# A change to a kernel

A Trainium2 kernel in Tile. Each change is traced through the code before it is run; then its result is given, and at the end why.

## The inputs

From the reference program:

~~~python
D_MODEL = 1024
BATCH = 1
SEQ = 256
DEPTH = 1
CHUNK = 64
Q_BLOCK = 128
HEAD_DIM = 64
D_MIX = D_MODEL
SB_HEADS = 8
SB_WIDTH = SB_HEADS * HEAD_DIM
RW_WIDTH = D_MIX - SB_WIDTH
RW_HEADS = RW_WIDTH // HEAD_DIM
DECAY_LORA = 64
AAA_LORA = 64
GATE_LORA = 128
RW_PROJ = 3 * RW_WIDTH + DECAY_LORA + AAA_LORA + GATE_LORA
PROJ_WIDTH = 3 * SB_WIDTH + RW_PROJ
D_FF = 2816
FFN_HALF = 0.5
RMS_EPS = 1e-6
LNX_EPS = 64e-5
GRID_W = 64
CTX_LEN = 256
A_HEADS = 8
A_KV_HEADS = 2
A_GROUPS = A_HEADS // A_KV_HEADS
B_HEADS = 8
B_KV_HEADS = 2
B_GROUPS = B_HEADS // B_KV_HEADS
WINDOW = 128
BLOCK = 128
ROPE_THETA = 10000.0
CONV_WIDTH = 3
LN_EPS = 1e-5
QK_EPS = 1e-6
N_MOD = 6
DEEPNORM_ALPHA = (2.0 * DEPTH) ** 0.25
DEEPNORM_BETA = (8.0 * DEPTH) ** -0.25
OFF_QA = 0
OFF_KA = OFF_QA + A_HEADS * HEAD_DIM
OFF_VA = OFF_KA + A_KV_HEADS * HEAD_DIM
OFF_QB = OFF_VA + A_KV_HEADS * HEAD_DIM
OFF_KB = OFF_QB + B_HEADS * HEAD_DIM
OFF_VB = OFF_KB + B_KV_HEADS * HEAD_DIM
def setup_inputs(seed=0):
    out = dict(first_inputs(seed))
    for name, value in second_inputs(seed + 1).items():
        if name != "x":
            out[name + "_2"] = value
    return out
def setup_inputs(seed=0):
    import zlib
    import numpy as np
    out = dict(_drawn_inputs(seed))
    spreads = {}
    factors = {'sb_q_norm': 4.313,
     'sb_k_norm': 4.529,
     'rw_w2': 6.397,
     'rw_a0': 4.218,
     'rw_k_k': 5.569,
     'rw_k_a': 3.489,
     'rw_ln_w': 4.018,
     'rw_ln_b': 8.0,
     'norm_ffn2': 3.541,
     'ctx_2': 8.0,
     'c_ctx_2': 5.106,
     'b_mod_2': 6.092,
     'b_in_2': 8.0,
     'attn_sink_2': 8.0,
     'q_norm_g_2': 8.0,
     'k_norm_g_2': 8.0,
     'w_branch_b_2': 3.617,
     'ln1_b_2': 2.872,
     'conv_b_2': 8.0,
     'ln2_b_2': 2.851}
    for name, (base, spread) in spreads.items():
        noise = np.random.default_rng([zlib.crc32(name.encode()), seed]).standard_normal(out[name].shape)
        drawn = base * np.exp(spread * noise) if base else spread * noise
        out[name] = jnp.asarray(drawn.astype(out[name].dtype))
    for name, factor in factors.items():
        out[name] = (out[name] * factor).astype(out[name].dtype)
    return out
~~~

## The kernel

This version passes the check below. Parts that the changes do not touch are left out, as marked.

~~~python
import math
from contextlib import ExitStack
import numpy as np
import concourse.bass as bass
import concourse.tile as tile
from concourse import mybir
F32 = mybir.dt.float32
F32R = mybir.dt.float32r
I32 = mybir.dt.int32
AF = mybir.ActivationFunctionType
ALU = mybir.AluOpType
AX = mybir.AxisListType
D = 1024
DFF = 2816
T = 256
RMS_EPS = 1e-6
# ... lines 17 to 20 left out
class Stream:
    def __init__(self, e, ahead=3, dma_ahead=6):
        self.e, self.ahead, self.dma_ahead = e, ahead, dma_ahead
        self.src, self.raw, self.parts = [], {}, {}
        self.nd = self.ns = 0
        self.pool = set()
    def add(self, ap, kt, cols, use=None):
        self.src.append((ap, kt, cols, use))
        return len(self.src) - 1
    def stage(self):
        self.pool |= set(range(len(self.src), len(self.src) + NPOOL))
    def load(self, i):
        e, nc = self.e, self.e.nc
        while self.nd < len(self.src) and self.nd <= i + self.dma_ahead:
            ap, kt, cols, _ = self.src[self.nd]
# ... lines 36 to 39 left out
    def prefetch(self, i):
        e, nc = self.e, self.e.nc
        self.load(i)
        while self.ns < len(self.src) and self.ns <= i + self.ahead:
            ap, kt, cols, use = self.src[self.ns]
            raw = self.raw.pop(self.ns)
            if use is not None:
# ... lines 47 to 62 left out
def kblock(w, k0, kt, c0, cols):
    return w[k0 * 128:(k0 + kt) * 128, c0:c0 + cols].rearrange("(k p) f -> p k f", p=128)
# ... lines 65 to 68 left out
def rsqrt(e, v, shape, tag, bufs=None):
    nc = e.nc
    if shape[1] == 1:
        vh = e.small.tile(shape, F32, tag=tag + "h", name="rs_h")
        nc.vector.tensor_scalar(vh, v, -0.5, None, op0=ALU.mult)
    s = e.small.tile(shape, I32, tag=tag + "i", name="rs_i", bufs=bufs)
    nc.vector.tensor_scalar(s, v.bitcast(I32), 1, None, op0=ALU.logical_shift_right)
    y = e.small.tile(shape, F32, tag=tag + "y", name="rs_y", bufs=bufs and 2)
    nc.vector.tensor_scalar(y.bitcast(I32), s, -1.0, float(0x5F3759DF), op0=ALU.mult, op1=ALU.add)
    for _ in range(3):
        t = e.small.tile(shape, F32, tag=tag + "t", name="rs_t", bufs=bufs)
        if shape[1] == 1:
            nc.vector.scalar_tensor_tensor(t, y, vh, y, op0=ALU.mult, op1=ALU.mult)
        else:
            nc.vector.tensor_tensor(t, y, y, op=ALU.mult)
            nc.vector.scalar_tensor_tensor(t, t, -0.5, v, op0=ALU.mult, op1=ALU.mult)
        y2 = e.small.tile(shape, F32, tag=tag + "y", name="rs_y", bufs=bufs and 2)
# ... lines 86 to 116 stand in the diff
FF_W = 256
def ff_blocks(e, wg, wu, wd, c_u=0, extra=lambda m: None):
    s = e.stream
    plan = []
    s.stage()
    n = DFF // FF_W
    for m in range(n):
        c = m * FF_W
        g = [s.add(kblock(wg, k, 4, c, FF_W), 4, FF_W) for k in (0, 4)]
        u = [s.add(kblock(wu, k, 4, c_u + c, FF_W), 4, FF_W) for k in (0, 4)]
        cd = {0: (), n - 1: (c - FF_W, c)}.get(m, (c - FF_W,))
        plan.append((g, u, [s.add(kblock(wd, o // 128 + j, 1, 0, D), 1, D) for o in cd for j in range(FF_W // 128)]))
        extra(m)
    return plan
def ffn(e, p, plan, xh, xl, prep, act, done, hook=lambda group: None):
# ... lines 132 to 134 left out
    hs = []
    for gi, (g, u, d) in enumerate(plan):
        hh = p.tile([128, nj, T], F32R, tag="hh", name="hh", bufs=3)
        hl = p.tile([128, nj, T], F32R, tag="hl", name="hl", bufs=3)
        if gi == 0:
            tok = token_first(e, lambda: p.tile([128, FF_W], F32, tag="tok", name="tok"), g, xh, xl, prep)
        ps = [e.psw.tile([128, 2, T], F32, tag="wk", name="ps_gu") for _ in range(nj)]
        for n, bl in enumerate((g, u)):
            if gi == 0 and n == 0:
                continue
            for kb in range(2):
                wh, wl = s.get(bl[kb])
                for k in range(4):
                    for j in range(nj):
                        js = slice(j * 128, (j + 1) * 128)
                        mm3(nc, ps[j][:, n, :], wh[:, k, js], wl[:, k, js],
                            xh[kb][:, k, :], xl[kb][:, k, :], kb + k == 0, kb == 1 and k == 3)
        if gi == 0:
            y = [[e.psa.tile([128, 512], F32, tag="acc", name="y") for _ in range(2)] for _ in range(2)]
# ... lines 154 to 158 left out
        hs += [(hh[:, j, :], hl[:, j, :]) for j in range(nj)]
        last = gi == len(plan) - 1
        if d:
# ... lines 162 to 167 left out
            for j, i, half in order:
                if db[j] is None:
                    db[j] = s.get(d[j])
                wh, wl = db[j]
                fs, ts = slice(half * 512, (half + 1) * 512), slice(i * 128, (i + 1) * 128)
                mm3x(nc, y[i][half], hs[j][0][:, ts], hs[j][1][:, ts], wh[:, 0, fs], wl[:, 0, fs],
# ... lines 174 to 176 left out
            hs = hs[nj:]
        hook(gi)
def token_first(e, tmp, g, xh, xl, prep):
    nc = e.nc
    tok, parts = [], []
    for i in range(2):
        prep(i)
        ps = e.psa.tile([128, FF_W], F32, tag="acc", name="ps_tok")
        ts = slice(i * 128, (i + 1) * 128)
        for kb in range(2):
            if i == 0:
                parts.append(e.stream.get(g[kb]))
            wh, wl = parts[kb]
            for k in range(4):
                mm3x(nc, ps, xh[kb][:, k, ts], xl[kb][:, k, ts], wh[:, k, :], wl[:, k, :],
# ... lines 192 to 196 left out
def mm3x(nc, out, xh, xl, wh, wl, start, stop):
    nc.tensor.matmul(out, xh, wh, start=start, stop=False)
    nc.tensor.matmul(out, xh, wl, start=False, stop=False)
    nc.tensor.matmul(out, xl, wh, start=False, stop=stop)
# ... lines 201 to 210 left out
def make_env(ctx, tc):
# ... lines 212 to 214 left out
    e.small = ctx.enter_context(tc.tile_pool(name="small", bufs=3))
    e.wraw = ctx.enter_context(tc.tile_pool(name="wraw", bufs=WR))
    e.wsp = ctx.enter_context(tc.tile_pool(name="wsp", bufs=WS))
    e.dram = ctx.enter_context(tc.tile_pool(name="dram", bufs=1, space=bass.MemoryType.DRAM))
    e.xp = ctx.enter_context(tc.tile_pool(name="xp", bufs=1))
    e.psa = ctx.enter_context(tc.tile_pool(name="psa", bufs=4, space=bass.MemoryType.PSUM))
    e.psw = ctx.enter_context(tc.tile_pool(name="psw", bufs=4, space=bass.MemoryType.PSUM))
    e.stream = Stream(e)
    return e
def bcast_row(e, pool, row, tag, n=D):
# ... lines 225 to 241 stand in the diff
NB = 21
WB = 2
WIDTH = 3
HS_ = 1
SIDE = 0.7
NPOOL = 4
SIDE2 = 0.9
NT2 = 5
WR = 4
# ... lines 251 to 260 left out
def mix_blocks(e, w_in, w_out):
    s = e.stream
    pl = {}
# ... lines 264 to 266 left out
    pl["wag"] = [s.add(kblock(w_in, k, 4, 3072, 256), 4, 256) for k in (0, 4)]
    pl["rk"] = cols(2048)
    pl["rr"] = cols(1536)
    pl["rv"] = cols(2560)
    pl["q"] = cols(0)
    pl["k"] = cols(512)
    pl["v"] = cols(1024)
    pl["out"] = [s.add(kblock(w_out, k, 1, 0, D), 1, D) for k in range(8)]
    return pl
def proj_tok(e, bl, ps, src):
    kt = 8 // len(bl)
    for b, blk in enumerate(bl):
        wh, wl = e.stream.get(blk)
        for out, (xh, xl, i) in zip(ps, src):
            ts = slice(i * 128, (i + 1) * 128)
            for k in range(b * kt, (b + 1) * kt):
                mm3x(e.nc, out, xh[k // 4][:, k % 4, ts], xl[k // 4][:, k % 4, ts], wh[:, k % kt, :], wl[:, k % kt, :],
                     k == 0, k == 7)
            yield 3 * kt
def proj_feat(e, bl, xh, xl, n, done):
    kt = 8 // len(bl)
    ps = [e.psw.tile([128, T], F32, tag="wk", name="ps_f") for _ in range(n)]
    for b, blk in enumerate(bl):
        wh, wl = e.stream.get(blk)
        for j in range(n):
            js = slice(j * 128, (j + 1) * 128)
            for k in range(b * kt, (b + 1) * kt):
                mm3(e.nc, ps[j], wh[:, k % kt, js], wl[:, k % kt, js], xh[k // 4][:, k % 4, :], xl[k // 4][:, k % 4, :],
# ... lines 295 to 298 left out
def vec_columns(e, a):
# ... lines 300 to 313 left out
    ps = e.psw.tile([128, 32], F32, tag="wk", name="ps_v")
# ... lines 315 to 322 left out
def mix_consts(e, p, a):
# ... lines 324 to 332 left out
    run(vec)
# ... lines 334 to 340 left out
def mix_stage(e, p, x, sts, a, pl, consts):
# ... lines 342 to 344 left out
    def A(name):
        return p.tile([128, 1024], F32, tag="A", name=name, bufs=NA)
    def B(name, n=4):
        return p.tile([128, n, 512 // n], F32, tag="B", name=name, bufs=NB)
    def big(ap, b):
        return ap.rearrange("p (b n) -> p b n", b=b)
    xh, xl = split_tiles(p, "xh", "A", NA), split_tiles(p, "xl", "A", NA)
    early = A("early")
    w2, a2, selT = early[0:65, 0:512], early[64:128, 512:1024], early[0:8, 512:1024]
    for t, src in ((w2[0:64, :], a["rw_w2"][0]), (w2[64:65, :], a["rw_w0"][0:1, :]), (a2, a["rw_a2"][0]), (selT, a["sel"])):
        nc.sync.dma_start(t, src)
# ... lines 356 to 362 stand in the diff
        with e.tc.high_priority(HS_):
            nc.scalar.activation(dst, ps, AF.Copy, scale=e.omu[:, vc:vc + 1])
            nc.vector.scalar_tensor_tensor(dst[:, 1:T], ps[:, 0:T - 1], e.vec[:, V_MU + vc:V_MU + vc + 1], dst[:, 1:T],
                                           op0=ALU.mult, op1=ALU.add)
    def rw_cols(key, n, vc, dst):
        run(proj_feat(e, pl[key], xh, xl, n, lambda j, ps: shifted(ps, vc + j, dst[:, j, :])))
    def sb_cols(key):
        pss = [e.psw.tile([128, 512], F32, tag="wk", name="ps_qk") for _ in range(2)]
        yield from proj_tok(e, pl[key], pss, [(xh, xl, 0), (xh, xl, 1)])
        v = e.small.tile([128, 16], F32, tag="v16", name="v16")
        for i, ps in enumerate(pss):
            t1 = B("t1", 1)[:, 0, :]
            nc.scalar.square(t1, ps)
            nc.vector.reduce_sum(v[:, 8 * i:8 * i + 8], t1.rearrange("p (h d) -> p h d", h=8), axis=AX.X)
        nc.vector.tensor_scalar(v, v, 1.0 / 64, RMS_EPS, op0=ALU.mult, op1=ALU.add)
        rs = rsqrt(e, v, [128, 16], "r16")
        qn = []
        for i, ps in enumerate(pss):
            qn.append(B("qn", 1)[:, 0, :])
            nc.vector.tensor_tensor(qn[i].rearrange("p (h d) -> p h d", h=8), ps.rearrange("p (h d) -> p h d", h=8),
                                    rs[:, 8 * i:8 * i + 8].unsqueeze(2).to_broadcast([128, 8, 64]), op=ALU.mult)
        return qn
    def sb_T(key, qn):
        dst = big(A(key + "T"), 4)
        for i in range(2):
            pt = e.psw.tile([128, 4, 128], F32, tag="wk", name="ps_qkT")
# ... lines 389 to 398 left out
    for j in range(2):
        pt = e.psw.tile([128, T], F32, tag="wk", name="ps_wag")
# ... lines 401 to 406 left out
    psn = e.psa.tile([128, 2, 8], F32, tag="acc", name="ps_n")
# ... lines 408 to 411 left out
    nv = e.small.tile([128, 16], F32, tag="v16", name="nv")
    nc.vector.tensor_scalar(nv, psn.rearrange("p i h -> p (i h)"), 1e-24, None, op0=ALU.max)
    rt = rsqrt(e, nv, [128, 16], "r16")
    rn = p.tile([8, T], F32, name="rn")
    psr = e.psa.tile([8, T], F32, tag="acc", name="ps_rn")
# ... lines 417 to 423 left out
    for i in range(2):
        ps = e.psa.tile([128, 512], F32, tag="acc", name="ps_z")
# ... lines 426 to 428 left out
    for m in range(2):
        ps = e.psa.tile([128, 2, T], F32, tag="acc", name="ps_a")
# ... lines 431 to 442 left out
    PP = [A("PP").rearrange("p (c i s t) -> p c i s t", c=2, i=2, s=2) for _ in range(2)]
    PI = big(A("PI"), 4)
    for c in range(4):
        ps = e.psa.tile([128, 2, 2, 128], F32, tag="acc", name="ps_cs")
# ... lines 447 to 454 left out
    for m in range(2):
        ps = e.psa.tile([128, 2, T], F32, tag="acc", name="ps_b")
# ... lines 457 to 479 left out
    psb = e.psa.tile([128, 2, 8], F32, tag="acc", name="ps_bonus")
# ... lines 481 to 484 left out
    def token_major(src, dst):
        for i in range(2):
            ps = e.psa.tile([128, 4, 128], F32, tag="acc", name="ps_tm")
            for c in range(4):
                nc.tensor.transpose(ps[:, c, :], src(c, i), e.ident)
# ... lines 490 to 493 left out
    XA = [[p.tile([128, 4, 128], F32, tag="B", name="XA", bufs=NB) for _ in range(2)] for _ in range(2)]
# ... lines 495 to 499 left out
                           ps[:, 2 * hg:2 * hg + 2, :].rearrange("p c (h n) -> p c h n", h=2))
    token_major(lambda c, i: PP[c // 2][:, c % 2, i, 1, :], to_xa)
    token_major(feat(bt), to(Bt))
    token_major(feat(kt), to(Kt))
    token_major(feat(xv), to(Vt))
    lnwb = big(A("lnwb"), 2)
    for n, v in enumerate(("rw_ln_w", "rw_ln_b")):
        nc.gpsimd.dma_start(lnwb[:, n, :], a[v][0].partition_broadcast(128))
    yl = big(A("yl"), 2)
# ... lines 509 to 530 stand in the diff
    def side():
        nonlocal osb
        qn = yield from sb_cols("q")
        kn = yield from sb_cols("k")
        qT = sb_T("q", qn)
        yield 4
        sv = big(A("sv"), 2)
        pss = [e.psw.tile([128, 512], F32, tag="wk", name="ps_v") for _ in range(2)]
        yield from proj_tok(e, pl["v"], pss, [(xh, xl, 0), (xh, xl, 1)])
        for i, ps in enumerate(pss):
            nc.scalar.copy(sv[:, i, :], ps)
        kT = sb_T("k", kn)
        yield 4
        osb = big(A("osb"), 2)
        for g in (0, 2):
            yield from stick_pair(e, A, B, g, qT, kT, sv, gain, osb)
        out_tiles()
        out_T(0, 0, 4)
        yield HOLD
# ... lines 550 to 563 stand in the diff
        pass
def alternate(*steps):
    steps = list(steps)
    while steps:
        for t in list(steps):
            n = next(t, None)
            if n is None:
                steps.remove(t)
            else:
                yield n
HOLD = -1
def interleave(main, side, ratio, late=None):
    owed, held, free = 0.0, False, False
    for n in main:
# ... lines 578 to 583 left out
        while owed > 0:
            m = next(side, None)
            if m is None:
# ... lines 587 to 593 left out
def rwkv_stage(e, p, B, A, big, PP, PC, bt, kt, Bt, Kt, Vt, XA, bonus, wag, g2, lnwb, yl):
    nc, c_ = e.nc, e.cst
    HS = [slice(0, 64), slice(64, 128)]
    def bc(m, n, w=128):
        return m.unsqueeze(1).to_broadcast([128, n, w])
    Rh = big(A("Rh"), 4)
    def states(hg, HB, GT):
        M = None
        for n in range(1, 4):
            pc = PC[:, 2 * hg:2 * hg + 2, (n - 1) // 2, (n - 1) % 2:(n - 1) % 2 + 1].to_broadcast([128, 2, 64])
            if n == 1:
                M = HB[0]
            else:
                ps = e.psa.tile([128, 2, 64], F32, tag="acc", name="ps_M")
# ... lines 608 to 617 left out
            cs = slice(n * 64, (n + 1) * 64)
            yq = yl[:, i, :].rearrange("p (c q d) -> p c q d", q=2, d=64)
            for par in range(2):
                ps = e.psa.tile([128, 2, 64], F32, tag="acc", name="ps_y2")
# ... lines 622 to 627 left out
        hs = slice(hg * 256, (hg + 1) * 256)
        def h4(t):
            return t.rearrange("p i (h d) -> p i h d", d=64)
        def s4(t):
            return t.unsqueeze(3).to_broadcast([128, 2, 4, 64])
        yv = yl[:, :, hs]
        pg = e.psa.tile([128, 2, 256], F32, tag="acc", name="ps_g2")
        for i in range(2):
            nc.tensor.matmul(pg[:, i, :], wag[:, 1, i * 128:(i + 1) * 128], g2[:, hs], start=True, stop=True)
        bv = B("bv", 2)
        for i in range(2):
            nc.gpsimd.tensor_tensor(bv[:, i, :].rearrange("p (h d) -> p h d", h=4),
# ... lines 640 to 645 stand in the diff
        nc.vector.tensor_scalar(mean, mean, 1.0 / 64, None, op0=ALU.mult)
        nc.vector.tensor_tensor(h4(yv), h4(yv), s4(mean), op=ALU.subtract)
        yield 4
        s2 = B("s2", 2)
        nc.scalar.square(s2, yv)
        v = e.small.tile([128, 2, 4], F32, tag="vy", name="vy")
# ... lines 652 to 663 stand in the diff
        first = [rwkv_unit(e, p, B, bc, HS, hg, i, PP[hg], PC, bt, kt, Bt, Kt, Vt, XA[i][hg], yl, Rh, HB, GT)
                 for i in range(2)]
        tasks += [(first[0], ()), (first[1], ()), (states(hg, HB, GT), first)]
        last = tasks[-1][0]
    active, ended = [], []
    while tasks or active:
        while tasks and len(active) < WIDTH and all(t in ended for t in tasks[0][1]):
            active.append(tasks.pop(0)[0])
            if active[-1] is last:
                yield HOLD
        for t in list(active):
            n = next(t, None)
            if n is None:
# ... lines 677 to 680 left out
def rwkv_unit(e, p, B, bc, HS, hg, i, PPh, PC, bt, kt, Bt, Kt, Vt, XA, yl, Rh, HB, GT):
    nc, c_ = e.nc, e.cst
    RB, U, AB = (B(n) for n in ("RB", "U", "AB"))
    ts = slice(i * 128, (i + 1) * 128)
# ... lines 685 to 687 left out
    for par in range(2):
        ps = e.psa.tile([128, 2, 2, 128], F32, tag="acc", name="ps_m1")
        for j in range(2):
            nc.tensor.matmul(ps[:, j], bt[HS[par], c0 + j, ts], PPh[HS[par], j, i], start=True, stop=True)
# ... lines 692 to 694 left out
    for par in range(2):
        ps = e.psa.tile([128, 2, 128], F32, tag="acc", name="ps_m3")
        for j in range(2):
            nc.tensor.matmul(ps[:, j, :], PPh[HS[par], j, i, 1, :], bt[HS[par], c0 + j, ts], start=True, stop=True)
# ... lines 699 to 701 left out
    Tm, RK, AK = (B(n) for n in ("Tm", "RK", "AK"))
    nc.gpsimd.tensor_tensor(Tm, AB, bc(c_["m1"], 4), op=ALU.mult)
    nc.gpsimd.tensor_tensor(Tm, Tm, bc(e.ident, 4), op=ALU.add)
    for par in range(2):
        ps = e.psa.tile([128, 2, 2, 128], F32, tag="acc", name="ps_m2")
        for j in range(2):
            nc.tensor.matmul(ps[:, j], kt[HS[par], c0 + j, ts], PPh[HS[par], j, i], start=True, stop=True)
# ... lines 709 to 713 left out
    yv = yl[:, i, hg * 256:(hg + 1) * 256].rearrange("p (h n) -> p h n", h=4)
    for dst, src in ((XA[:, :, 0:64], AK), (yv, RK)):
        ps = e.psa.tile([128, 4, 64], F32, tag="acc", name="ps_x")
        for u in range(4):
            nc.tensor.matmul(ps[:, u, :], src[:, u, :], head(Vt, u), start=True, stop=True)
        nc.scalar.copy(dst, ps)
        yield 4
    for s in (2, 4, 8, 16, 32):
        nb = 64 // s
        def part(t, o):
            return t.rearrange("p h (b o s) -> p h b o s", o=2, s=s)[:, :, :, o, :]
        Q = B("Q")
        ps = e.psa.tile([128, 4, 128], F32, tag="acc", name="ps_q")
# ... lines 727 to 730 left out
        pu = e.psa.tile([128, 4, nb, s], F32, tag="acc", name="ps_u")
        for u in range(4):
            nc.tensor.matmul(pu[:, u], Tm[:, u, :], part(Q, 1)[:, u], start=True, stop=True)
        nc.vector.tensor_tensor(part(U, 1), part(U, 1), pu, op=ALU.add)
        if s < 32:
            pt = e.psa.tile([128, 4, nb, s], F32, tag="acc", name="ps_t")
            for u in range(4):
                nc.tensor.matmul(pt[:, u], Q[:, u, :], part(Tm, 0)[:, u], start=True, stop=True)
            nc.vector.tensor_tensor(part(Tm, 0), part(Tm, 0), pt, op=ALU.add)
        yield 8
    ST = B("ST")
    ps = e.psa.tile([128, 4, 128], F32, tag="acc", name="ps_st")
# ... lines 743 to 746 left out
    ps = e.psa.tile([128, 4, 64], F32, tag="acc", name="ps_y")
    for u in range(4):
        nc.tensor.matmul(ps[:, u, :], RB[:, u, :], ST[:, u, 0:64], start=True, stop=True)
    nc.vector.tensor_tensor(yv, yv, ps, op=ALU.add)
    ps = e.psa.tile([128, 2, 128], F32, tag="acc", name="ps_r")
    for u in range(4):
        nc.tensor.matmul(ps[HS[u % 2], u // 2, :], ST[:, u, 64:128], RB[:, u, :], start=True, stop=True)
    nc.vector.tensor_tensor(Rh[:, c0:c0 + 2, ts], ps, PPh[:, :, i, 0, :], op=ALU.add)
    yield 8
    for half in range(2):
# ... lines 757 to 760 left out
        ps = e.psa.tile([128, 2, 64], F32, tag="acc", name="ps_h")
# ... lines 762 to 766 left out
        nc.vector.tensor_tensor(HB[n], ps, PC[:, c0:c0 + 2, i, half:half + 1].to_broadcast([128, 2, 64]), op=ALU.mult)
        if n > 0:
            ps = e.psa.tile([128, 2, 64], F32, tag="acc", name="ps_g")
# ... lines 770 to 774 left out
def stick_pair(e, A, B, g0, qT, kT, sv, gain, osb):
    nc, c_ = e.nc, e.cst
    HS = [slice(0, 64), slice(64, 128)]
    gs = (g0, g0 + 1)
    def bc2(m):
        return m.unsqueeze(1).to_broadcast([128, 2, 128])
    L, W = ({g: A(n)[:, 0:768].rearrange("p (b j t) -> p b j t", b=3, j=2) for g in gs} for n in "LW")
    for g in gs:
        for j in range(2):
            hp = HS[j]
            ps = e.psw.tile([128, 3, 128], F32, tag="wk", name="ps_z")
# ... lines 786 to 800 left out
    for g in gs:
        ps = e.psw.tile([128, 2, 2, 128], F32, tag="wk", name="ps_c")
# ... lines 803 to 806 left out
        ps = e.psw.tile([128, 2, 128], F32, tag="wk", name="ps_c2")
# ... lines 808 to 816 left out
    for g in gs:
        ps = e.psw.tile([128, 2, 2, 64], F32, tag="wk", name="ps_o")
        for j in range(2):
            hs = slice((2 * g + j) * 64, (2 * g + j + 1) * 64)
            nc.tensor.matmul(ps[:, 0, j, :], W[g][:, 0, j, :], sv[:, 0, hs], start=True, stop=True)
            nc.tensor.matmul(ps[:, 1, j, :], W[g][:, 1, j, :], sv[:, 0, hs], start=True, stop=False)
            nc.tensor.matmul(ps[:, 1, j, :], W[g][:, 2, j, :], sv[:, 1, hs], start=False, stop=True)
        pss.append(ps.rearrange("p i j d -> p (i j) d"))
        yield 6
    v = e.small.tile([128, 8], F32, tag="v8", name="v8")
    s2 = B("so", 8)
    for n, pv in enumerate(pss):
        sl = slice(4 * n, 4 * n + 4)
        nc.scalar.square(s2[:, sl], pv)
    nc.vector.reduce_sum(v, s2, axis=AX.X)
    nc.vector.tensor_scalar(v, v, 1.0 / 64, RMS_EPS, op0=ALU.mult, op1=ALU.add)
    r = rsqrt(e, v, [128, 8], "r8")
    for n, (g, pv) in enumerate(zip(gs, pss)):
        sl = slice(4 * n, 4 * n + 4)
        nc.vector.tensor_tensor(s2[:, sl], pv, r[:, sl].unsqueeze(2).to_broadcast([128, 4, 64]), op=ALU.mult)
        nc.gpsimd.tensor_tensor(osb[:, :, g * 128:(g + 1) * 128], s2[:, sl].rearrange("p (i j) d -> p i (j d)", i=2),
                                gain[:, g * 128:(g + 1) * 128].unsqueeze(1).to_broadcast([128, 2, 128]), op=ALU.mult)
    yield PAUSE
ALPHA = 2.0 ** 0.25
class Mod:
    def __init__(self, e, a):
        self.e, self.a = e, a
        self.acc, self.ready = {}, []
        self.rows = e.dram.tile([2, 6, D], F32, name="mod")
    def extra(self, vectors, groups):
        todo = [(r, k) for r in vectors for k in range(8)]
        def go(m):
            if m in groups:
                n, o = len(groups), groups.index(m)
                for r, k in todo[o * len(todo) // n:(o + 1) * len(todo) // n]:
                    self.e.stream.add(kblock(self.a["w_mod_2"][0], k, 1, r * D, D), 1, D,
                                      lambda raw, r=r, k=k: self.step(r, k, raw))
        return go
    def begin(self):
# ... lines 856 to 862 left out
        ps = e.psw.tile([128, 16], F32, tag="wk", name="ps_c")
# ... lines 864 to 866 left out
    def step(self, r, k, raw):
        nc = self.e.nc
        for v in range(2 if r < 2 else 1):
            c = self.c[:, 8 * v + k:8 * v + k + 1]
            if k == 0:
                self.acc[r, v] = self.pool.tile([128, D], F32, tag="macc", name="macc", bufs=4)
                nc.vector.tensor_scalar(self.acc[r, v], raw[:, 0, :], c, None, op0=ALU.mult)
            else:
                nc.vector.scalar_tensor_tensor(self.acc[r, v], raw[:, 0, :], c, self.acc[r, v], op0=ALU.mult, op1=ALU.add)
        if k == 7:
            self.ready.append([r, 2])
    def finish(self, now=False):
# ... lines 879 to 881 left out
        while self.ready and (now or self.ready[0][1] <= 0):
# ... lines 883 to 886 left out
            bias = self.a["b_mod_2"][0:1, r * D:(r + 1) * D]
            for q in range(2 * nv):
                nc.gpsimd.dma_start(bm[32 * q:32 * q + 1, :], bias[:, (q % 2) * 512:(q % 2 + 1) * 512])
            ps = e.psw.tile([128, 512], F32, tag="wk", name="ps_mod")
# ... lines 891 to 907 left out
    ps = e.psw.tile([128, n], F32, tag="wk", name="ps_col")
# ... lines 909 to 912 left out
def affine_T(e, tmp, src, half, i, sc, sh, dst_h, dst_l):
    nc = e.nc
    ps = e.psw.tile([128, 4, 128], F32, tag="wk", name="ps_aT")
# ... lines 916 to 924 left out
    sl = slice(i * 128, (i + 1) * 128)
# ... lines 926 to 947 left out
    for name, src, n in (("sink", "attn_sink_2", 8), ("qg", "q_norm_g_2", 64), ("kg", "k_norm_g_2", 64)):
# ... lines 949 to 964 left out
        for half in range(2):
# ... lines 966 to 971 left out
def attn_stage(e, p, x, a, pl, c_):
    nc = e.nc
    sink = c_["sink"]
    def A(name):
        return p.tile([128, 1024], F32, tag="A", name=name, bufs=NA2)
# ... lines 977 to 985 left out
    def kv_products(src):
        out = []
        for n in range(2):
            ps = e.psa.tile([128, 2, 256], F32, tag="acc", name="ps_kv")
            for i in range(2):
                ts = slice(i * 128, (i + 1) * 128)
                for b, (wh, wl) in enumerate(kvb[n]):
                    for k in range(4):
                        mm3x(nc, ps[:, i, :], src[0][b][:, k, ts], src[1][b][:, k, ts], wh[:, k, :], wl[:, k, :],
# ... lines 995 to 999 left out
    def head_norm(t, n, g):
        sq = twide("sq")[:, 0:n * 64]
        nc.scalar.square(sq, t)
        v = e.small.tile([128, n], F32, tag=f"v{n}", name="v")
        nc.vector.reduce_sum(v, heads(sq), axis=AX.X)
        nc.vector.tensor_scalar(v, v, 1.0 / 64, 1e-6, op0=ALU.mult, op1=ALU.add)
        r = rsqrt(e, v, [128, n], f"r{n}")
        nc.vector.tensor_tensor(heads(t), heads(t), r.unsqueeze(2).to_broadcast([128, n, 64]), op=ALU.mult)
        nc.gpsimd.tensor_tensor(heads(t), heads(t), g.unsqueeze(1).to_broadcast([128, n, 64]), op=ALU.mult)
    def rope2(t, n, i, dst):
# ... lines 1010 to 1014 left out
        for o in range(2):
            nc.gpsimd.tensor_tensor(s5[:, :, :, o, :], t5[:, :, :, 1 - o, :],
                                    sn[:, :, o, :].unsqueeze(1).to_broadcast([128, n, 2, 16]), op=ALU.mult)
        nc.vector.tensor_tensor(heads(t), heads(t), cos.unsqueeze(1).to_broadcast([128, n, 64]), op=ALU.mult)
        nc.vector.tensor_tensor(dst, twice(t, n), twice(sw, n), op=ALU.add)
    def twice(t, n):
        return heads(t).unsqueeze(2).to_broadcast([128, n, 2, 64])
# ... lines 1022 to 1024 left out
    def keys(pss, st0):
        k2 = []
        for n, ps in enumerate(pss):
            bias = c_["bkv"][:, n, :]
            k = twide("k")[:, 0:256]
            nc.vector.tensor_tensor(k.rearrange("p (i c) -> p i c", i=2), ps[:, :, 0:128],
                                    bias[:, 0:128].unsqueeze(1).to_broadcast([128, 2, 128]), op=ALU.add)
            nc.vector.tensor_tensor(V[n][:, st0:st0 + 2, :, 0:64],
                                    ps[:, :, 128:256].rearrange("p i (h d) -> p i h d", h=2),
                                    heads(bias[:, 128:256]).unsqueeze(1).to_broadcast([128, 2, 2, 64]), op=ALU.add)
# ... lines 1035 to 1037 left out
            if st0 == 0:
# ... lines 1039 to 1044 left out
    def keys_T(k2, st0):
        for n in range(2):
            pt = e.psw.tile([128, 2, 2, 128], F32, tag="wk", name="ps_kT")
# ... lines 1048 to 1050 left out
            ks = slice(st0 * 128, (st0 + 2) * 128)
# ... lines 1052 to 1055 left out
    def query_products(n):
        pss = [e.psw.tile([128, 512], F32, tag="wk", name="ps_q2") for _ in range(2)]
        run(proj_tok(e, pl["q"][n], pss, [(*hx, 0), (*hx, 1)]))
# ... lines 1059 to 1061 left out
        for i, ps in enumerate(pss):
# ... lines 1063 to 1070 left out
    def queries_T(n, q2):
        qT[n] = [p.tile([128, 8, 128], F32R, tag="A", name=f"qT{n}", bufs=NA2) for _ in range(2)]
        for i in range(2):
            for h2 in range(2):
                pt = e.psw.tile([128, 4, 128], F32, tag="wk", name="ps_qT")
# ... lines 1076 to 1084 left out
        for half in range(2):
# ... lines 1086 to 1094 left out
    run(queries_T(0, q0))
    gates = []
    def gate(n):
# ... lines 1098 to 1103 left out
        yield from proj_feat(e, pl["gate"][n], *hx, 2, act)
    o = [view(A(f"o{n}"), 2) for n in range(2)]
    def scores(n, i, hs, nm, P):
        kv = hs // 4
        ps = e.psa.tile([128, 512], F32, tag="acc", name="ps_s")
        q = qT[n][i][:, hs, :]
        nc.tensor.matmul(ps, q, kh[n][:, kv, :], start=True, stop=False)
        nc.tensor.matmul(ps, q[0:64], kl[n][:, kv, :], start=False, stop=True)
        if n == 0:
            ms = slice((1 - i) * 128, (2 - i) * 128)
            nc.vector.tensor_tensor(ps[:, ms], ps[:, ms], c_["win"][:, i * 128:(i + 1) * 128], op=ALU.add)
        m = e.small.tile([128, 1], F32, tag="m1", name="m1")
        nc.vector.reduce_max(m, ps, axis=AX.X)
        c = nm[:, hs % 4:hs % 4 + 1]
        if n == 0:
            nc.vector.tensor_scalar(c, m, -0.125, c_["nsink"][:, hs:hs + 1], op0=ALU.mult, op1=ALU.min)
        else:
            nc.vector.tensor_scalar(c, m, -0.125, None, op0=ALU.mult)
        nc.scalar.activation(P, ps, AF.Exp, scale=0.125, bias=c)
    def values(n, hs, P, po):
        pt = e.psa.tile([128, 4, 128], F32, tag="acc", name="ps_pT")
        for st in range(4):
            nc.tensor.transpose(pt[:, st, :], P[:, st * 128:(st + 1) * 128], e.ident)
        PT = p.tile([128, 4, 128], F32, tag="PT", name="PT", bufs=2)
        if hs % 2:
# ... lines 1129 to 1132 left out
        for st in range(4):
            nc.tensor.matmul(po, PT[:, st, :], V[n][:, st, hs // 4, :], start=st == 0, stop=st == 3)
    def attention(n):
        for i in range(2):
            prev = None
            for hs in range(9):
                if hs < 8:
                    if hs % 4 == 0:
                        nm = e.small.tile([128, 4], F32, tag="nm", name="nm")
                    P = p.tile([128, 512], F32, tag="P", name="P", bufs=3)
                    scores(n, i, hs, nm, P)
                    yield 2
                if prev is not None:
                    ph, pP, pnm = prev
                    if ph % 4 == 0:
                        po = e.psw.tile([128, 4, 65], F32, tag="wk", name="ps_pv")
                    yield from values(n, ph, pP, po[:, ph % 4, :])
                    yield 4
                    if ph % 4 == 3:
                        den = e.small.tile([128, 4], F32, tag="den", name="den")
                        if n == 0:
                            es = e.small.tile([128, 4], F32, tag="es", name="es")
# ... lines 1155 to 1159 left out
                        rd = e.small.tile([128, 4], F32, tag="rd", name="rd")
                        nc.vector.reciprocal(rd, den)
                        nc.vector.tensor_tensor(o[n][:, i, (ph - 3) * 64:(ph + 1) * 64].rearrange("p (h d) -> p h d", d=64),
                                                po[:, :, 0:64], rd.unsqueeze(2).to_broadcast([128, 4, 64]), op=ALU.mult)
                if hs < 8:
                    prev = (hs, P, nm)
    def side():
        q = queries(1, q1)
        yield 6
        for n in range(2):
            yield from gate(n)
        yield from queries_T(1, q)
        for n in range(2, 8):
            yield from gate(n)
    side = side()
    oT = []
    for n in range(2):
# ... lines 1177 to 1179 left out
        th, tl = ([p.tile([128, 4, T], F32R, tag="A", name=f"oT{n}{q}", bufs=NA2)] for q in "hl")
        for i in range(2):
            split_T(e, o[n][:, i, :], 0, i, th, tl)
        oT.append((th[0], tl[0]))
    run(side)
    mh, ml = split_tiles(p, "mh", "A", NA2), split_tiles(p, "ml", "A", NA2)
    for n in range(4):
        bl = [e.stream.get(b) for b in pl["branch"][n]]
        for j in range(2):
            f = 2 * n + j
            js = slice(j * 128, (j + 1) * 128)
            ps = e.psw.tile([128, 2, T], F32, tag="wk", name="ps_br")
# ... lines 1192 to 1205 left out
    sts = stats(e, x)
    y = [[e.psa.tile([128, 512], F32, tag="acc", name="y2") for _ in range(2)] for _ in range(2)]
    bl = {}
    for k, i, half in ([(k, i, half) for k in range(4) for i in range(2) for half in range(2)]
                       + [(k, i, half) for i in range(2) for half in range(2) for k in range(4, 8)]):
        if k not in bl:
            bl[k] = e.stream.get(pl["out"][k])
        wh, wl = bl[k]
        ts, fs = slice(i * 128, (i + 1) * 128), slice(half * 512, (half + 1) * 512)
# ... lines 1215 to 1220 stand in the diff
    nc.vector.tensor_tensor(t, ps, g[:, fs], op=ALU.mult)
    nc.vector.scalar_tensor_tensor(x[:, fs], x[:, fs], ALPHA, t, op0=ALU.mult, op1=ALU.add)
    nc.vector.bn_stats(st[:, half, :], x[:, fs])
def ln_finish(e, x, st):
    nc = e.nc
    mv = e.small.tile([128, 2], F32, tag="mv", name="mv")
    nc.vector.bn_aggr(mv, st)
    v = e.small.tile([128, 1], F32, tag="v1", name="v1")
    nc.vector.tensor_scalar(v, mv[:, 1:2], 1e-5, None, op0=ALU.add)
    r = rsqrt(e, v, [128, 1], "r1")
    for h in range(2):
        fs = slice(h * 512, (h + 1) * 512)
        nc.vector.tensor_scalar(x[:, fs], x[:, fs], mv[:, 0:1], r, op0=ALU.subtract, op1=ALU.mult)
# ... lines 1234 to 1250 left out
def conv_consts(e, p, a):
    nc = e.nc
    cwv = a["conv_w_2"][0]
    cw0 = yield from columns(e, p, "cw0", [cwv[0], cwv[1]])
    cw1 = yield from columns(e, p, "cw1", [cwv[2], a["conv_b_2"][0]])
    c2 = yield from columns(e, p, "c2", [e.mod.rows[0, 3], e.mod.rows[0, 4], a["ln1_g_2"][0], a["ln1_b_2"][0]])
    sc = p.tile([128, 8], F32, name="sc2")
    sh = p.tile([128, 8], F32, name="sh2")
    nc.vector.tensor_scalar(c2[:, 8:16], c2[:, 8:16], 1.0, None, op0=ALU.add)
    nc.vector.tensor_tensor(sc, c2[:, 8:16], c2[:, 16:24], op=ALU.mult)
    nc.vector.tensor_tensor(sh, c2[:, 8:16], c2[:, 24:32], op=ALU.mult)
    nc.vector.tensor_tensor(sh, sh, c2[:, 0:8], op=ALU.add)
    return sc, sh, [cw0, cw1]
def conv_stage(e, p, x, a, plan, sts, out, consts):
    nc = e.nc
    sc, sh, cw = consts
    e.stream.load(plan[0][0][0])
# ... lines 1268 to 1274 stand in the diff
    e.mod.pool = p
    rows = {}
    for name, src in (("ln1_g", a["ln1_g_2"][0]), ("ln1_b", a["ln1_b_2"][0]), ("ln2_g", a["ln2_g_2"][0]),
                      ("ln2_b", a["ln2_b_2"][0])):
        rows[name] = p.tile([128, D], F32, name=name, bufs=1)
        nc.sync.dma_start(rows[name], src.partition_broadcast(128))
    sts = stats(e, x)
    def hook(group):
        e.mod.finish()
        if group == 8:
            rows["g2"] = p.tile([128, D], F32, name="g2", bufs=1)
# ... lines 1286 to 1290 left out
    def done(i, half, y):
        fs = slice(half * 512, (half + 1) * 512)
        residual(e, p.tile([128, 512], F32, tag="gy", name="gy"), x[i], y, rows["g2"], fs, sts[i], half)
        if half == 1:
            ln_finish(e, x[i], sts[i])
            for h in range(2):
                hs = slice(h * 512, (h + 1) * 512)
                nc.vector.tensor_tensor(x[i][:, hs], x[i][:, hs], rows["ln2_g"][:, hs], op=ALU.mult)
                nc.vector.tensor_tensor(x[i][:, hs], x[i][:, hs], rows["ln2_b"][:, hs], op=ALU.add)
                nc.sync.dma_start(out[0, i * 128:(i + 1) * 128, hs], x[i][:, hs])
    ffn(e, p, plan, xh, xl, prep, conv_act(e, p, cw), done, hook)
# ... lines 1302 to 1350 left out
_OUT = (1, T, D)
STAGES = ("ffn1", "mix", "ffn2", "second")
def selectors():
    return (np.arange(512)[None, :] // 64 == np.arange(8)[:, None]).astype(np.float32)
def load_consts(e, pool, name, src, where):
    t = pool.tile([128, src.shape[1]], F32, name=name)
    e.nc.sync.dma_start(t, src)
    return {k: t[:, o:o + w] for k, (o, w) in where.items()}
def build(tc, a, out, stages=STAGES):
    nc = tc.nc
    with ExitStack() as ctx:
        e = make_env(ctx, tc)
        x = []
        for i in range(2):
            t = e.xp.tile([128, D], F32, tag=f"x{i}", name=f"x{i}")
# ... lines 1366 to 1369 left out
        pl = {}
        e.mod = Mod(e, a) if "second" in stages else None
        for s in stages:
            if s == "mix":
                pl[s] = mix_blocks(e, a["w_in"][0], a["w_out"][0])
            elif s == "second":
                pl[s] = attn_blocks(e, a["w_in_2"][0], a["w_branch_a_2"][0], a["w_branch_b_2"][0], a["w_out_2"][0])
                pl["conv"] = ff_blocks(e, a["w_up_2"][0], a["w_up_2"][0], a["w_down_2"][0], DFF,
                                       e.mod.extra(MOD_V[2], MOD_G[2]))
            else:
                part = int(s == "ffn2")
                pl[s] = ff_blocks(e, a[s + "_gate"][0], a[s + "_up"][0], a[s + "_down"][0],
                                  extra=e.mod.extra(MOD_V[part], MOD_G[part]) if e.mod else lambda m: None)
        sts = stats(e, x)
        for i in range(2):
            for h in range(2):
# ... lines 1386 to 1391 stand in the diff
            def step(self):
                try:
                    next(self.gen)
                except StopIteration as r:
                    self.result, self.open = r.value, False
            def hook(self, group):
                if self.open and group >= self.at:
                    self.step()
            def __call__(self):
                while self.open:
                    self.step()
                return self.result
        def ffn_stage(name, *steps):
            def hook(group):
                for t in steps:
                    t.hook(group)
                if mod:
                    mod.finish(group == DFF // FF_W - 1)
# ... lines 1410 to 1416 stand in the diff
            sts = ffn_stage("ffn1", *([Steps(mod.begin(), 0)] if mod else []), consts,
                            Steps((load_gain(e, a["norm_mix"][0]) for _ in range(1)), 2))
            with tc.tile_pool(name="mix", bufs=1) as p:
                sts = mix_stage(e, p, x, sts, a, pl["mix"], consts())
        with tc.tile_pool(name="convc", bufs=1) as pv:
            conv = Steps(conv_consts(e, pv, a), CONV_AT)
            with tc.tile_pool(name="ctx", bufs=1) as pc:
                ctx_ = Steps(ctx_stage(e, pc, a), 1)
                sts = ffn_stage("ffn2", *([ctx_, conv] if mod else []))
                if mod:
                    with tc.tile_pool(name="attn", bufs=1) as p:
                        sts = attn_stage(e, p, x, a, pl["second"], ctx_())
            if mod:
                with tc.tile_pool(name="conv", bufs=2) as p:
                    conv_stage(e, p, x, a, pl["conv"], sts, out, conv())
# ... lines 1432 to 1434 left out
def kernel(**inputs):
    import concourse.bacc as bacc
    from concourse.bass_utils import run_bass_kernel_spmd
# ... lines 1438 to 1452 left out
~~~

## The check

Each version is built for the chip and then run in the instruction-level simulator with its race detector on. The run must end, and the outputs must be finite and agree with the reference within bounds. A version can fail by a data race, a semaphore race, a deadlock, NaN or inf, wrong values, a read of memory that it has not written, or a refusal by the build. The simulator fills memory that was never written with NaN and refuses most reads of bytes that still belong to an earlier tile. Tile gives a tile its slot at its first write; tiles of one tag take their slots in the order in which the code first writes them, while other ready work may be reordered; a deadlock over slots is found when the kernel is built.

## Change 1, to the kernel above

~~~diff
--- before.py
+++ after.py
@@ -86,31 +86,39 @@
         nc.vector.scalar_tensor_tensor(y2, t, 1.5, y, op0=ALU.add, op1=ALU.mult)
         y = y2
     return y
-def split_T(e, src, half, i, dst_h, dst_l, k0=0):
+def split_T(e, src, half, i, dst_h, dst_l, k0=0, ps=None):
     nc = e.nc
     n = src.shape[1] // 128
-    ps = e.psw.tile([128, n, 128], F32, tag="wk", name="ps_T")
+    if ps is None:
+        ps = e.psw.tile([128, n, 128], F32, tag="wk", name="ps_T")
     for j in range(n):
         nc.tensor.transpose(ps[:, j, :], src[:, j * 128:(j + 1) * 128], e.ident)
     dh, dl = (d[half][:, k0:k0 + n, i * 128:(i + 1) * 128] for d in (dst_h, dst_l))
     nc.scalar.copy(dh, ps)
     nc.vector.tensor_tensor(dl, ps, dh.bitcast(F32), op=ALU.subtract)
 def stats(e, x):
-    return [e.small.tile([128, 2, 6], F32, tag="st", name="st") for _ in x]
-def rms_norm_T(e, x, sts, g, xn, dst_h, dst_l, tiles=(0, 1)):
-    nc = e.nc
-    for i in tiles:
-        mv = e.small.tile([128, 2], F32, tag="mv", name="mv")
-        nc.vector.bn_aggr(mv, sts[i])
-        v = e.small.tile([128, 1], F32, tag="v1", name="v1")
-        nc.vector.scalar_tensor_tensor(v, mv[:, 0:1], mv[:, 0:1], mv[:, 1:2], op0=ALU.mult, op1=ALU.add)
-        nc.vector.tensor_scalar(v, v, RMS_EPS, None, op0=ALU.add)
-        r = rsqrt(e, v, [128, 1], "r1")
-        t = xn()
-        for h in range(2):
-            sl = slice(h * 512, (h + 1) * 512)
-            nc.vector.scalar_tensor_tensor(t[:, sl], x[i][:, sl], r, g[:, sl], op0=ALU.mult, op1=ALU.mult)
-            split_T(e, t[:, sl], h, i, dst_h, dst_l)
+    return [e.small.tile([128, 2, 6], F32, tag="st", name="st", bufs=4) for _ in x]
+def rms_vec(e, x, st, g, t):
+    nc = e.nc
+    mv = e.small.tile([128, 2], F32, tag="mv", name="mv")
+    nc.vector.bn_aggr(mv, st)
+    v = e.small.tile([128, 1], F32, tag="v1", name="v1")
+    nc.vector.scalar_tensor_tensor(v, mv[:, 0:1], mv[:, 0:1], mv[:, 1:2], op0=ALU.mult, op1=ALU.add)
+    nc.vector.tensor_scalar(v, v, RMS_EPS, None, op0=ALU.add)
+    r = rsqrt(e, v, [128, 1], "r1")
+    for h in range(2):
+        sl = slice(h * 512, (h + 1) * 512)
+        nc.vector.scalar_tensor_tensor(t[:, sl], x[:, sl], r, g[:, sl], op0=ALU.mult, op1=ALU.mult)
+def rms_norm_T(e, x, sts, i, xn, dst_h, dst_l):
+    t = e.xn0 if i == 0 else xn()
+    if i == 1:
+        rms_vec(e, x[i], sts[i], e.g, t)
+    for h in range(2):
+        split_T(e, t[:, h * 512:(h + 1) * 512], h, i, dst_h, dst_l)
+def early_norm(e, x, sts, i):
+    if i == 0:
+        e.xn0 = e.xp.tile([128, D], F32, tag="xn0", name="xn0")
+        rms_vec(e, x[0], sts[0], e.g, e.xn0)
 def load_gain(e, row):
     e.g = e.xp.tile([128, D], F32, tag="gB", name="gB")
     e.nc.sync.dma_start(e.g, row.partition_broadcast(128))
@@ -225,17 +233,19 @@
     t = pool.tile([128, n], F32, tag=tag, name=tag)
     e.nc.scalar.dma_start(t, row.partition_broadcast(128))
     return t
-def swiglu_stage(e, p, x, sts, plan, hook):
+def swiglu_stage(e, p, x, sts, plan, hook, early):
     nc = e.nc
     xh, xl = split_tiles(p, "xh", bufs=1), split_tiles(p, "xl", bufs=1)
     e.stream.load(plan[0][0][0])
     st0, sts = sts, stats(e, x)
     def prep(i):
-        rms_norm_T(e, x, st0, e.g, lambda: p.tile([128, D], F32, tag="xn", name="xn"), xh, xl, (i,))
+        rms_norm_T(e, x, st0, i, lambda: p.tile([128, D], F32, tag="xn", name="xn"), xh, xl)
     def done(i, half, y):
         fs = slice(half * 512, (half + 1) * 512)
         nc.vector.scalar_tensor_tensor(x[i][:, fs], y, 0.5, x[i][:, fs], op0=ALU.mult, op1=ALU.add)
         nc.vector.bn_stats(sts[i][:, half, :], x[i][:, fs])
+        if early and half == 1:
+            early_norm(e, x, sts, i)
     ffn(e, p, plan, xh, xl, prep, swiglu_act(e, p), done, hook)
     return sts
 NA = 18
@@ -356,7 +366,7 @@
     e.stream.load(pl["wag"][0])
     st0, sts = sts, stats(e, x)
     def prep(i):
-        rms_norm_T(e, x, st0, e.g, lambda: A("xn"), xh, xl, (i,))
+        rms_norm_T(e, x, st0, i, lambda: A("xn"), xh, xl)
     tok = token_first(e, lambda: B("tok", 2)[:, 0, :], pl["wag"], xh, xl, prep)
     load_gain(e, a["norm_ffn2"][0])
     def shifted(ps, vc, dst):
@@ -509,22 +519,27 @@
     oh, ol = [], []
     def out_T(part, k0, k1):
         for i in range(2):
-            split_T(e, (osb, yl)[part][:, i, k0 * 128:k1 * 128], 0, i, oh[part:], ol[part:], k0)
+            split_T(e, (osb, yl)[part][:, i, k0 * 128:k1 * 128], 0, i, oh[part:], ol[part:], k0,
+                    e.psa.tile([128, k1 - k0, 128], F32, tag="acc", name="ps_oT"))
+    pso = []
     def out(part, k0, k1):
+        if not pso:
+            pso.extend([e.psw.tile([128, 512], F32, tag="wk", name="ps_o") for _ in range(2)] for _ in range(2))
         bl = [e.stream.get(b) for b in pl["out"][4 * part + k0:4 * part + k1]]
         for i in range(2):
             ts = slice(i * 128, (i + 1) * 128)
             for half in range(2):
-                ps = e.psw.tile([128, 512], F32, tag="wk", name="ps_o")
                 fs = slice(half * 512, (half + 1) * 512)
                 for k in range(k0, k1):
                     wh, wl = bl[k - k0]
-                    mm3x(nc, ps, oh[part][:, k, ts], ol[part][:, k, ts], wh[:, 0, fs], wl[:, 0, fs],
-                         k == k0, k == k1 - 1)
+                    mm3x(nc, pso[i][half], oh[part][:, k, ts], ol[part][:, k, ts], wh[:, 0, fs], wl[:, 0, fs],
+                         part + k == 0, part == 1 and k == 3)
                     yield 3
-                nc.vector.tensor_tensor(x[i][:, fs], x[i][:, fs], ps, op=ALU.add)
-                if part == 1:
+                if part == 1 and k1 == 4:
+                    nc.vector.tensor_tensor(x[i][:, fs], x[i][:, fs], pso[i][half], op=ALU.add)
                     nc.vector.bn_stats(sts[i][:, half, :], x[i][:, fs])
+            if part == 1 and k1 == 4:
+                early_norm(e, x, sts, i)
     def out_tiles():
         for l, n in ((oh, "oh"), (ol, "ol")):
             l.append(p.tile([128, 4, T], F32R, tag="A", name=n, bufs=NA))
@@ -550,14 +565,16 @@
         yield 6
         for k0 in (0, 2):
             yield from out(0, k0, k0 + 2)
+        out_tiles()
+        out_T(1, 0, 2)
+        yield 2
+        yield from out(1, 0, 2)
     osb = None
     side = side()
     interleave(rwkv_stage(e, p, B, A, big, PP, PC, bt, kt, Bt, Kt, Vt, XA, bonus, wag, g2, lnwb, yl), side, SIDE, LATE)
     run(side)
-    out_tiles()
-    for k0 in (0, 2):
-        out_T(1, k0, k0 + 2)
-    run(out(1, 0, 4))
+    out_T(1, 2, 4)
+    run(out(1, 2, 4))
     return sts
 def run(steps):
     for _ in steps:
@@ -640,6 +657,9 @@
                                     Vt[:, i, hs].rearrange("p (h d) -> p h d", h=4),
                                     bonus[:, i, 4 * hg:4 * hg + 4].unsqueeze(2).to_broadcast([128, 4, 64]), op=ALU.mult)
         nc.gpsimd.tensor_tensor(bv, bv, lnwb[:, 1, hs].unsqueeze(1).to_broadcast([128, 2, 256]), op=ALU.add)
+        gw = B("gw", 2)
+        nc.vector.tensor_tensor(gw, pg, lnwb[:, 0, hs].unsqueeze(1).to_broadcast([128, 2, 256]), op=ALU.mult)
+        nc.vector.tensor_tensor(bv, pg, bv, op=ALU.mult)
         yield 4
         mean = e.small.tile([128, 2, 4], F32, tag="mean", name="mean")
         nc.vector.reduce_sum(mean, h4(yv), axis=AX.X)
@@ -652,12 +672,11 @@
         nc.vector.reduce_sum(v, h4(s2), axis=AX.X)
         vf = v.rearrange("p i h -> p (i h)")
         nc.vector.tensor_scalar(vf, vf, 1.0 / 64, 64e-5, op0=ALU.mult, op1=ALU.add)
+        nc.gpsimd.tensor_tensor(yv, yv, gw, op=ALU.mult)
         r = rsqrt(e, vf, [128, 8], "r8")
         yield 4
         nc.vector.tensor_tensor(h4(yv), h4(yv), s4(r.rearrange("p (i h) -> p i h", i=2)), op=ALU.mult)
-        nc.vector.tensor_tensor(yv, yv, lnwb[:, 0, hs].unsqueeze(1).to_broadcast([128, 2, 256]), op=ALU.mult)
         nc.vector.tensor_tensor(yv, yv, bv, op=ALU.add)
-        nc.vector.tensor_tensor(yv, yv, pg, op=ALU.mult)
     tasks = []
     for hg in range(2):
         HB, GT = {}, {}
@@ -1215,6 +1234,8 @@
         mm3x(nc, y[i][half], mh[k // 4][:, k % 4, ts], ml[k // 4][:, k % 4, ts], wh[:, 0, fs], wl[:, 0, fs], k == 0, k == 7)
         if k == 7:
             residual(e, t512("gy"), x[i], y[i][half], g1, fs, sts[i], half)
+        if i == 0 and half == 1:
+            ln_finish(e, x[0], sts[0])
     return sts
 def residual(e, t, x, ps, g, fs, st, half):
     nc = e.nc
@@ -1268,7 +1289,8 @@
     xh, xl = split_tiles(p, "xh", bufs=1), split_tiles(p, "xl", bufs=1)
     st0 = sts
     def prep(i):
-        ln_finish(e, x[i], st0[i])
+        if i == 1:
+            ln_finish(e, x[i], st0[i])
         for half in range(2):
             affine_T(e, lambda: p.tile([128, 4, 128], F32, tag="hT", name="hT"), x[i][:, half * 512:(half + 1) * 512],
                      half, i, sc, sh, xh, xl)
@@ -1386,6 +1408,7 @@
                 nc.vector.bn_stats(sts[i][:, h, :], x[i][:, h * 512:(h + 1) * 512])
         if stages[0] != "second":
             load_gain(e, a["norm_" + stages[0]][0])
+            early_norm(e, x, sts, 0)
         class Steps:
             def __init__(self, gen, at):
                 self.gen, self.at, self.result, self.open = gen, at, None, True
@@ -1410,7 +1433,7 @@
             with tc.tile_pool(name=name, bufs=2) as p:
                 if mod:
                     mod.pool = p
-                return swiglu_stage(e, p, x, sts, pl[name], hook)
+                return swiglu_stage(e, p, x, sts, pl[name], hook, name == "ffn1")
         mod = e.mod
         with tc.tile_pool(name="mixc", bufs=1) as pm:
             consts = Steps(mix_consts(e, pm, a), 2)
~~~

### Trace

1. Hunks in order.
- `split_T`: optional `ps` argument. `stats`: tag "st" gets `bufs=4`. `rms_norm_T` is split into `rms_vec`, `rms_norm_T` and `early_norm`. New tile `e.xn0`, [128,1024] fp32, tag "xn0" in `e.xp` (bufs=1).
- `swiglu_stage`: `early` flag, `early_norm` called in `done` at half 1.
- `mix_stage.prep`: new call form.
- `out_T` takes its PSUM from `psa` "acc". `out` keeps four `psw` "wk" tiles `pso` open over all eight k. The residual add happens only at the end, followed by `early_norm`.
- `side`: adds `out_tiles()`, `out_T(1,0,2)`, `out(1,0,2)`. The tail keeps only (1,2,4).
- RWKV finish: new B tile `gw`, `bv *= pg`, GpSimd `yv *= gw`, two multiplies removed.
- `attn_stage`: `ln_finish(e, x[0], sts[0])` inside the output loop.
- `conv_stage.prep`: `ln_finish` only for i == 1.
- `build`: `early_norm` after the first `load_gain`, and `early = name == "ffn1"`.

2. Is `e.xn0` written with the right gain before each read?
- ffn1: `load_gain(norm_ffn1)`, then `early_norm(e, x, sts, 0)`, after the `bn_stats` of both halves. `prep(0)` reads it.
- mix: `load_gain(norm_mix)` runs through the hook at group 2. `early_norm` runs in `done`, after `bn_stats` of half 1. `e.g` is the mix gain by then, as `done` belongs to the last of 11 groups.
- ffn2: `load_gain(norm_ffn2)` follows `token_first` in the mix stage. `early_norm` in `out` follows both halves of i = 0.
- After ffn2, `early` is False.
Each new `xn0` tile waits only for the transposes of the previous one, which come earlier in the code, so one slot suffices. The added space is 4 KiB per partition; the total cannot be formed.

3. Is the RWKV algebra kept? Before: ((y−m)·r·w + bv)·pg. After: (y−m)·(pg·w)·r + pg·bv, which is equal. `s2` is squared from `yv` before the GpSimd multiply in code order, and Tile orders that write after the read. `gw` and `bv` each take one PSUM input (`pg`) on VectorE. The GpSimd multiply touches only SBUF tiles (`yv`, `gw`). All operands are legal.

4. Are the `pso` groups sound? Each is [128,512] fp32, one bank of its own. `start = part + k == 0` holds only at part 0, k 0. `stop` holds at part 1, k 3. The calls (0,0,2), (0,2,4), (1,0,2), (1,2,4) cover the eight k once each. The four tiles fill all four "wk" slots until the last add. This is why `out_T` uses `psa`. Whether any RWKV step takes "wk" in that span: every printed allocation in `rwkv_stage` and `rwkv_unit` uses `psa` "acc". The suspicion of a slot deadlock finds no support in the printed lines.

5. Does `out_T(1, 0, 2)` read finished `yl` columns 0:256? That depends on the HOLD handling in `interleave` and on lines 550 to 563, which are largely left out. No finding is drawn here.

6. Does the new `ln_finish` in `attn_stage` run once? The added lines are
`if i == 0 and half == 1:` / `ln_finish(e, x[0], sts[0])`,
at the same indentation as `if k == 7:`, so they are in the loop body and not under that test. The loop order is:
- First list, k in 0..3, then i, then half: (0,0,0), (0,0,1), (0,1,0), (0,1,1), (1,0,0), (1,0,1), and so on.
- Second list, i, then half, then k in 4..7: (4..7,0,0), (4..7,0,1), (4..7,1,0), (4..7,1,1).

The condition holds at (0,0,1), (1,0,1), (2,0,1), (3,0,1), and at (4,0,1) through (7,0,1). That is eight calls, of which only the last follows both `residual` calls of i = 0.

7. What does the first call read? At trip (0,0,1), `ln_finish` issues `nc.vector.bn_aggr(mv, st)` with `st = sts[0]`. That tile comes from `sts = stats(e, x)`, directly above the allocation of `y`. Its only printed writer is `nc.vector.bn_stats(st[:, half, :], x[:, fs])` in `residual`, which is reached only under `if k == 7`. The first such trip is (7,0,0), position 16 + 4 = 20 in the loop. The first `ln_finish` is at position 2. Between `stats` and the loop, the printed lines are only `y` and `bl = {}`. So `bn_aggr` reads 48 bytes per partition that no instruction has written under this tile.

8. How does this fail? Three outcomes are considered.
- A tile gets its slot at its first write, and here the read comes first. The Trainium skill does not say whether the builder refuses that, so no refusal is claimed.
- If it builds, the "st" tag has seen several earlier tiles. The initial pair, the ffn1 pair, the mix pair and the ffn2 pair make 8, against 4 slots. Every slot has therefore been used, and the bytes belong to an earlier tile. The simulator refuses such a read.
- If the read were let through, `x[0]` would be normalised seven extra times with wrong statistics before and between the residuals, giving NaN or wrong values later.

The read itself comes first, on every schedule.

9. Remaining places. `conv_stage.prep(0)` now relies on the moved call, which is consistent with the intent. `bufs=4` on "st" would cover `st0` and `sts` even if they were live together. The extra `gw` raises pressure on tag "B" (NB = 21). `oh` and `ol` for part 1 now come from tag "A" (NA = 18) by an `out_tiles()` call inside `side`. A slot deadlock from these would show at build, but the live counts cannot be formed from the printed lines.

10. Weighing. The read of `sts[0]` by `bn_aggr` at trip (0,0,1), before any `bn_stats` into it, is certain. A build-time slot deadlock (steps 4 and 9), a refusal of the read-before-write, or an early read of `yl` (step 5) is possible but not shown. The NaN or wrong values of step 8 would come only after the faulty read. The forecast is a failure by a read of memory not written under that tile.

Verdict before the run: it reads memory that it has not written, or goes out of bounds (chance of passing: 2 in 100).

### Result

The version read memory that it had not written, or went out of bounds.

~~~text
RuntimeError: Attempt to read data for sbuf tensor st_9068 (id: 1359) accessed memory that's potentially conflicting with
  - st_2306 (line 100, 
~~~

## Trying a fix

Steps 6 and 7 found this. `st_9068` is the pair member `sts[0]` that `bn_aggr` reads at trip (0,0,1); `st_2306`, allocated at line 100, the return of `stats`, is an earlier tile whose bytes remain. The message is cut after "line 100,". The call needs the `k == 7` condition.

~~~diff
--- before.py
+++ after.py
@@ -1235,5 +1235,5 @@
         if k == 7:
             residual(e, t512("gy"), x[i], y[i][half], g1, fs, sts[i], half)
-        if i == 0 and half == 1:
+        if k == 7 and i == 0 and half == 1:
             ln_finish(e, x[0], sts[0])
     return sts
~~~

The call now runs only at (7,0,1), after both `residual` calls for `x[0]` have written both halves of `sts[0]`, so `bn_aggr` reads written bytes and `x[0]` is normalised once, as `prep(0)` expects. The build reached simulation, which speaks against a slot deadlock over tags "A", "B" or "wk". The early read of `yl` in step 5 would concern values, and could still be hidden behind this fault. A pass is likely. Chance of passing: 88 in 100.

The patched version passed the check.

The run confirms that one call after both `residual` calls of `x[0]` passes; the patched version was not run on a chip. The patch cures the fault without added order. `ln_finish` for `x[0]` still runs in `attn_stage`, as the change intended, so no part of the change is given up. The printed code shows no other place with this slip. The printed part of the message names no instruction; that the reader is `bn_aggr` on `sts[0]` is read from the code, and the pass bears it out, since the condition on the `ln_finish` call is all that the patch alters. The other hunks passed together; no run tested one alone.

## Why change 1 failed

The rule, from the check and the code: the bytes of a tile that a VectorE instruction such as `bn_aggr` reads must be written under the tile's own name before that read. Before the change, `ln_finish(e, x[i], st0[i])` stood in `prep` of `conv_stage`, which runs after `attn_stage` has returned, when every `residual` call of `attn_stage` is done. A chip would be harmed too, by the code alone: `ln_finish` rewrites `x[0]` in place seven times before its statistics are complete (not run).

The trace in hindsight. Steps 6 and 7 decided it, by the indentation and the count of trips. Step 5 is false in one point: lines 550 to 563 are printed in full in the diff, and what is left out is most of the HOLD handling in `interleave`. Step 8 left open a refusal by the builder; the build went through. Steps 4, 5 and 9 rested in part on left-out lines. The patched version keeps the four open `pso` tiles, the `out_T(1, 0, 2)` inside `side` and the added `gw` tile on tag "B". No slot deadlock arose at build, and the check accepted the values read from `yl`.

To carry over. When a finishing call that reads accumulated statistics is moved into an accumulation loop, list the trips on which its condition holds, and check that it fires only after the trips that write every part of the tile it reads, and only once where it rewrites its data in place.
